# A change to a kernel

A Trainium2 kernel in raw Bass. Each change is traced through the code before it is run; then its result is given, and at the end why.

## The inputs

From the reference program:

~~~python
D_MODEL = 1024
BATCH = 1
SEQ = 256
DEPTH = 2
CHUNK = 64
N_A_LAYERS = DEPTH // 2
N_B_LAYERS = DEPTH - N_A_LAYERS
RWKV_HEAD = 64
RWKV_HEADS = D_MODEL // RWKV_HEAD
DECAY_LORA = 64
A_LORA = 64
GATE_LORA = 160
LNX_EPS = 64e-5
DA_HEAD_DIM = 64
DA_HEADS = D_MODEL // (2 * DA_HEAD_DIM)
DA_V_DIM = 2 * DA_HEAD_DIM
ROPE_DIM = DA_HEAD_DIM // 4
ROPE_THETA = 500000.0
Q_BLOCK = 128
SUBLN_EPS = 1e-5
D_FF = ((8 * D_MODEL + 3 * 256 - 1) // (3 * 256)) * 256
NORM_EPS = 1e-6
DEPTH_2 = 1
GRID_W = 64
CTX_LEN = 256
HG_DIM = 128
HG_WIDTH = D_MODEL // 2
HG_HEADS = HG_WIDTH // HG_DIM
MLP_WIDTH = D_MODEL - HG_WIDTH
MLP_HEADS = 4
MLP_DIM = MLP_WIDTH // MLP_HEADS
MLP_CHUNK = 128
SCAN_CHUNK = 32
MIX_WIDTH = HG_WIDTH + MLP_WIDTH
PROJ_WIDTH = 5 * HG_WIDTH + 2 * MLP_WIDTH
D_FF_2 = 2816
CONV_W = 3
EPS = 1e-6
_drawn_inputs = setup_inputs
def setup_inputs(seed=0):
    out = dict(first_inputs(seed))
    for name, value in second_inputs(seed + 1).items():
        if name != "x":
            out[name + "_2"] = value
    return out
def setup_inputs(seed=0):
    import zlib
    import numpy as np
    out = dict(_drawn_inputs(seed))
    spreads = {}
    factors = {'rw_w1': 3.411,
     'rw_w2': 3.428,
     'rw_lnx_w': 4.044,
     'kv_g': 3.62,
     'k_norm_g': 5.536,
     'da_q_norm_g': 5.339,
     'da_lam_q2': 3.422,
     'da_subln_g': 5.789,
     'ctx_2': 8.0,
     'c_ctx_2': 8.0,
     'b_ada_2': 3.47,
     'norm_mix_2': 2.689,
     'norm_ffn_2': 2.844,
     'hg_norm_2': 6.037,
     'sgu_norm_g_2': 4.995,
     'sgu_norm_b_2': 8.0,
     'b_spatial_2': 5.621,
     'conv_b_2': 8.0}
    for name, (base, spread) in spreads.items():
        noise = np.random.default_rng([zlib.crc32(name.encode()), seed]).standard_normal(out[name].shape)
        drawn = base * np.exp(spread * noise) if base else spread * noise
        out[name] = __import__('jax').numpy.asarray(drawn.astype(out[name].dtype))
    for name, factor in factors.items():
        out[name] = (out[name] * factor).astype(out[name].dtype)
    return out
~~~

## The kernel

This version passes the check below. Parts that the changes do not touch are left out, as marked.

~~~python
import concourse.bass as bass
from concourse import mybir
from contextlib import ExitStack
import math
import numpy as np
F32 = mybir.dt.float32
F32R = mybir.dt.float32r
I32 = mybir.dt.int32
ALU = mybir.AluOpType
ACT = mybir.ActivationFunctionType
AXX = mybir.AxisListType.X
P = 128
D = 1024
KT = D // P
S = 256
TT = S // P
CH = 64
FF = 2816
FT = FF // P
# ... lines 20 to 27 left out
CHUNK = KT * 512
HALF = CHUNK // 2
RING = 5
SHARED = ("gu0", "gu2")
# ... lines 32 to 37 stand in the diff
        ("conv_b", FT), ("conv_w", 9 * FT), ("b_ada", 48), ("c", 16)]
CONS = [("ident", P), ("ones", P), ("head_sum", P), ("right_left", LEV * P), ("left_right", LEV * P), ("score_mask", 4 * P), ("rope_swap", P), ("cos", S), ("sin", S), ("chunk_mask", 3 * P)]
ROWS = [("sgu_g", 512), ("sgu_b", 512), ("b_spatial", 512), ("lam", 256)]
def offsets(table):
    at, out = 0, {}
# ... lines 43 to 49 left out
W_AT, N_WIDE = offsets([("lora1", 1), ("lora2", 1), ("k", 2), ("r", 2), ("v", 2), ("o", 2), ("gu0", 11), ("kv", 4), ("aq", 2),
# ... lines 51 to 53 left out
def stream():
# ... lines 55 to 76 stand in the diff
N_ADA = W_AT["ada"][1]
def unit_shape(stage, i):
# ... lines 79 to 85 stand in the diff
def build(nc, wide, down, x_t, ctx_t, cols, cons, rows, w_sp, out):
    with ExitStack() as ctx:
# ... lines 88 to 96 left out
        def sem(name):
            if name not in sems:
                sems[name] = ctx.enter_context(nc.semaphore(name))
            return sems[name]
        ring = sb("ring", [P, RING, HALF])
        high = sb("high", [P, HIGHS, HALF], F32R)
        resid = sb("resid", [P, KT, S])
        col = sb("col", [P, NCOL])
        con = sb("con", [P, NCON])
        buf = [sb(f"buf{i}", [P, KT, S]) for i in range(12)]
# ... lines 107 to 110 left out
        part = [rounded(f"part{i}", f"buf{i}", [P, KT, S]) for i in range(12)]
        banks = [ctx.enter_context(nc.psum_tensor(f"bank{i}", [P, 512], F32)) for i in range(NBANK)]
# ... lines 113 to 123 left out
            return work[:, 0, 1 + ROW_AT[name][0] // 512, :]
# ... lines 125 to 136 stand in the diff
            mids[0] += 1
            unit_end[UNIT_NO[(stage, i, half)]] = ("unit_used", mids[0])
        def unit_job(stage, i, half, key):
            unit_end[UNIT_NO[(stage, i, half)]] = key
        def plan_proj(name):
            for c in range(2):
                for j in range(2):
                    place((name, 2 * c + j))
                    unit_job(name, c, j, (name, 2 * c + j))
        def plan_tokens(stage, c, keys):
            for key in keys:
# ... lines 148 to 165 stand in the diff
            place(("l1", i))
        unit_job("lora1", 0, 0, ("l1", 3))
        unit_job("lora1", 0, 1, ("l1", 3))
        for j in range(4):
            place(("l2g", j))
        for cb in range(KT):
# ... lines 172 to 199 left out
        for n in ("ymean", "yvar"):
            for j in range(4):
# ... lines 202 to 212 stand in the diff
        for n in ("aksum", "aqsum"):
# ... lines 214 to 232 left out
        for j in (2, 3):
# ... lines 234 to 249 stand in the diff
                plan_tokens("in", d, [("in", d, 0), ("in", d, 1)])
# ... lines 251 to 268 left out
        for name in ("go", "gsum", "z"):
            for j in range(2):
# ... lines 271 to 279 stand in the diff
        slot_full = [sem(f"slot_full{r}") for r in range(RING)]
        def bank_of(key):
            return banks[jobs[key][0]]
        def wait_full(eng, key):
            b, use = jobs[key]
            eng.wait_ge(full[b], use + 1)
        def wait_freed(eng, key):
            b, use = jobs[key]
            eng.wait_ge(free[b], use + 1)
        def wait_unit(eng, u):
            end = unit_end[u]
            if end[0] == "unit_used":
                eng.wait_ge(sem("unit_used"), end[1])
            else:
                wait_full(eng, end)
# ... lines 295 to 299 left out
        class Lane:
            def __init__(self, eng, name):
                self.eng, self.sem, self.n = eng, sem(name), 0
            def go(self, ins):
                self.n += 1
                ins.then_inc(self.sem, 1)
# ... lines 306 to 350 left out
        av_tok = buf[5][:, :, :].rearrange("p (t a) b -> p t (a b)", t=TT)
        turn_t = buf[8]
        prob = buf[7][:, :, :].rearrange("p (w i q) n -> p w i (q n)", w=2, i=2)
# ... lines 354 to 364 stand in the diff
            return buf[8][:, 4 + 2 * (f % 2):6 + 2 * (f % 2), :].rearrange("p a b -> p (a b)")[:, 0:6 * 66].rearrange("p (r c) -> p r c", c=66)
# ... lines 366 to 382 left out
        ada = tiny[:, 0:96].rearrange("p (e c) -> p e c", c=2)
# ... lines 384 to 403 left out
        def load_x(eng, j):
            eng.dma_start(resid[:, 2 * j:2 * j + 2, :], x_t[:, 2 * j:2 * j + 2, :]).then_inc(sem(f"x_in{j}"), 16)
        with nc.Block() as block:
            @block.sync
            def _(sp):
# ... lines 409 to 414 left out
                for u, (stage, i, half, which, at) in enumerate(UNITS):
                    if u == RING:
                        sp.dma_start(con[:, first:NCON], cons[:, first:NCON]).then_inc(sem("masks_in"), 16)
# ... lines 418 to 427 stand in the diff
                    sp.dma_start(out[:, t, :], resid[:, t, :]).then_inc(sem("out_done"), 16)
                sp.wait_ge(sem("out_done"), 16 * KT)
            @block.tensor
            def _(pe):
                mm = nc.tensor.matmul
                def open_bank(key):
                    b, use = jobs[key]
                    if use > 0:
                        pe.wait_ge(free[b], use)
                    return banks[b]
                def close(ins, key):
                    ins.then_inc(full[jobs[key][0]], 1)
                def arrived(stage, i, half):
                    u = UNIT_NO[(stage, i, half)]
                    pe.wait_ge(sem("unit_low"), u + 1)
                    if stage in SHARED:
                        pe.wait_ge(sem("unit_low_rest"), FT * SHARED.index(stage) + 2 * i + half + 1)
                    return unit_views(u)[1:]
                def split_mm(bank, lhs, rhs, start, stop):
                    (al, ah), (bl, bh) = lhs, rhs
                    mm(bank, ah, bh, start=start, stop=False)
                    mm(bank, ah, bl, start=False, stop=False)
                    return mm(bank, al, bh, start=False, stop=stop)
# ... lines 451 to 454 left out
                def norm(n):
# ... lines 456 to 475 left out
                def tokens(stage, i, keys, x, first, which=(0, 1)):
                    for half in which:
# ... lines 478 to 488 left out
                        if not half:
                            last.then_inc(sem("unit_used"), 1)
# ... lines 491 to 495 left out
                def gate_up(n, c):
                    for i in range(2):
                        w = arrived(f"gu{n}", c, i)
                        key = ("gu", n, 2 * c + i)
# ... lines 500 to 521 stand in the diff
                wl0, wl1 = arrived("lora1", 0, 0), arrived("lora1", 0, 1)
                for i, (c0, m, src) in enumerate([(0, 64, 1), (64, 64, 2), (128, 128, 3), (256, 32, 3)]):
                    bank = open_bank(("l1", i))
                    for kt in range(KT):
                        wait_part(f"mix{src}", kt)
# ... lines 527 to 559 left out
                for pair in PAIRS:
                    for g in pair:
                        for c in range(2):
                            for hd in range(2):
                                key = ("sc", g, 2 * c + hd)
                                bank = open_bank(key)
                                part = slice(hd * CH, hd * CH + CH)
# ... lines 567 to 671 left out
                def ada_sum(c):
                    pe.wait_ge(sem("ada_read"), 2 * c + 2)
                    bank = open_bank(("ada", c))
                    for i in range(4):
                        for which in range(2 if c < 4 else 1):
# ... lines 677 to 691 stand in the diff
                for i, name in enumerate(("aksum", "aqsum")):
# ... lines 693 to 731 left out
                sum_heads(2)
# ... lines 733 to 740 stand in the diff
                            tri = const("score_mask", (0, 2)[d] * P)
                            for t in range(TT):
                                bank = open_bank(("csum", d, t))
# ... lines 744 to 748 left out
                    if c == 7:
                        pe.wait_ge(sem("ctx_k"), 1)
                        for d in range(2):
                            bank = open_bank(("cstate", d))
                            for h in range(HG):
                                for t in range(TT):
# ... lines 755 to 761 stand in the diff
# ... lines 762 to 821 left out
                for j in range(2):
                    bank = open_bank(("z", j))
                    for i in range(2):
                        h = 2 * j + i
                        for t in range(TT):
                            last = mm(bank[:, i * S + t * P:i * S + (t + 1) * P], vv_x[:, t, h * P:(h + 1) * P], wsp[:, h * P:(h + 1) * P],
                                      start=True, stop=True)
# ... lines 829 to 837 stand in the diff
# ... lines 838 to 840 left out
                def release(ins, key):
                    ins.then_inc(free[jobs[key][0]], 1)
                def split_to(n):
                    while done[0] < min(n, len(UNITS)):
                        u = done[0]
                        wait_slot(eng, u)
                        if u >= HIGHS:
                            wait_unit(eng, u - HIGHS)
# ... lines 849 to 851 left out
                def ahead(stage, i, half):
                    split_to(UNIT_NO[(stage, i, half)] + HIGHS + 1)
# ... lines 854 to 859 left out
                def square(n, src, j):
                    act_(piece(NORM_SQ[n], j), piece(src, j), ACT.Square).then_inc(sem("norm_sq"), 1)
                def root(n):
                    wait_full(eng, ("norm", n))
                    act_(rstd[:, :], bank_of(("norm", n))[:, 0:S], ACT.Ln, scale=1.0 / D, bias=eps_norm).then_inc(free[jobs[("norm", n)][0]], 1)
                    wait_freed(eng, ("norm", n))
                    act_(rstd[:, :], rstd[:, :], ACT.Exp, scale=-0.5).then_inc(sem("norm_root"), 1)
                def norm(n, src):
# ... lines 868 to 881 left out
                def rsqrt_of(jobs_out, n, eps, signal):
                    for key, dst in jobs_out:
                        wait_full(eng, key)
                        release(act_(dst, bank_of(key)[:, :], ACT.Ln, scale=1.0 / n, bias=eps), key)
                    for key, dst in jobs_out:
# ... lines 887 to 915 stand in the diff
# ... lines 916 to 972 left out
                for pair in PAIRS:
# ... lines 974 to 978 left out
                    for what in ("q0", "sa0", "q1", "sa1", "yt"):
                        for g in pair:
                            key = (what, g)
                            wait_full(eng, key)
                            if what == "yt":
                                dst, src = y_t[:, g, :], bank_of(key)[:, 0:S]
                            else:
                                i = {"q0": 0, "sa0": 1, "q1": 3}.get(what)
                                dst = work[:, g % 2, 3, 0:P] if i is None else work[:, g % 2, 0, i * P:(i + 1) * P]
                                src = bank_of(key)[:, 0:P]
# ... lines 989 to 1006 left out
                ffn(0)
                eng.wait_ge(sem("ctx_in"), 16)
# ... lines 1009 to 1016 stand in the diff
# ... lines 1017 to 1069 left out
                def context_gates(c):
                    if c == 1:
                        for d in range(2):
                            for t in range(TT):
                                wait_freed(eng, ("ctx", d, t))
                        act_(ck, cf, ACT.Sigmoid, scale=-1.0).then_inc(sem("gate_k"), 1)
# ... lines 1076 to 1087 stand in the diff
                        eng.dma_start(wsp, w_sp).then_inc(sem("wsp_in"), 16)
# ... lines 1089 to 1151 left out
                for j in range(2):
                    wait_freed(eng, ("go", j))
# ... lines 1154 to 1161 left out
                def gelu_of(f):
                    eng.wait_ge(sem("conv_done"), f + 1)
                    act_(gate_tmp(f), gate_tmp(f), ACT.Gelu).then_inc(sem("gate"), 1)
                for f in range(FT):
                    key = ("gu", 2, f)
                    wait_full(eng, key)
                    if f >= 2:
# ... lines 1169 to 1175 stand in the diff
                    if f >= 1:
# ... lines 1177 to 1185 stand in the diff
                own = Lane(pool, "pool_own")
# ... lines 1187 to 1190 left out
                for pair in PAIRS:
                    for l in range(LEV):
                        for g in pair:
# ... lines 1194 to 1203 left out
                                wait_full(pool, ("y", g, l - 1))
# ... lines 1205 to 1219 stand in the diff
                        pool.wait_ge(sem("ada_read"), n - 1)
                    pool.dma_start(ada_w(half), wide[W_AT["ada"][0] + c][:, HALF * half:HALF * (half + 1)].rearrange("p (k n) -> p k n", n=512))\
                        .then_inc(sem(f"ada_in{half}"), 16)
# ... lines 1223 to 1233 stand in the diff
                        load_ada(n)
                act_low_part(0, FT - 1)
                for f in range(FT):
                    act_low_part(1, f)
                add = nc.gpsimd.tensor_tensor
                pool.wait_ge(sem("sums_ready"), 1)
                for l in range(LEV + 1):
# ... lines 1241 to 1249 left out
                    own.step(add(pr, pr, sl[:, :, 0:1].to_broadcast([P, n, b]), ALU.add))
                    add(sl, sl, sr[:, :, 0:1].to_broadcast([P, n, b]), ALU.add).then_inc(sem("sums_ready"), 1)
                    pool.wait_ge(sem("sums_ready"), l + 2)
# ... lines 1253 to 1263 stand in the diff
                own = Lane(eng, "dve_own")
                v = nc.vector
                done = [0]
                def release(ins, key):
                    ins.then_inc(free[jobs[key][0]], 1)
# ... lines 1269 to 1277 left out
                def ahead(stage, i, half):
                    split_to(UNIT_NO[(stage, i, half)] + HIGHS + 1)
# ... lines 1280 to 1285 left out
                def emit(ins, kt):
                    if kt % 2:
                        ins.then_inc(sem("part_raw"), 1)
# ... lines 1289 to 1298 left out
                def add_resid(name):
                    for j in range(4):
# ... lines 1301 to 1303 left out
                        release(v.tensor_tensor(piece(resid, j), piece(resid, j), bank_of(key)[:, :], ALU.add), key)
                    for j in range(4):
# ... lines 1306 to 1324 stand in the diff
                    for f in range(FT):
# ... lines 1326 to 1331 stand in the diff
                eng.wait_ge(sem("col_in"), 16)
                eng.wait_ge(sem("con_in"), 16)
                own.go(v.tensor_scalar(one_minus_ka, pcol("k_a", 0, 8), -1.0, 1.0, ALU.mult, ALU.add))
# ... lines 1335 to 1368 left out
                for kt in range(KT):
                    ins = v.tensor_scalar(kk_t[:, kt, :], k_t[:, kt, :], pcol("k_k", kt), None, ALU.mult)
                    own.go(ins) if kt < KT - 1 else ins.then_inc(sem("kk_ready"), 1)
# ... lines 1372 to 1376 left out
                for j in range(4):
# ... lines 1378 to 1383 left out
                    eng.sem_inc(sem("kk_floor"), 1)
# ... lines 1385 to 1429 left out
                for pair in PAIRS:
# ... lines 1431 to 1437 left out
                    for g in pair:
                        nm, x, xt, y = (work[:, g % 2, i, :].rearrange("p (j n) -> p j n", j=4) for i in range(4))
                        eng.wait_ge(sem(f"nm_ready{g % 2}"), LEV * (g // 2) + 1)
                        v.tensor_tensor(x, nm, spread(ident, [P, 4, P]), ALU.add).then_inc(sem("x_ready"), 1)
# ... lines 1442 to 1476 left out
                for j in range(4):
                    eng.sem_inc(free[jobs[("ymean", j)][0]], 1)
# ... lines 1479 to 1492 left out
                def modulation(n):
# ... lines 1494 to 1497 left out
                    if c >= 2 and not half:
                        wait_full(eng, ("ada", c - 2))
                    acc = ada_acc(c)
                    both = range(2 if c < 4 else 1)
                    for k in range(KT // 2):
                        kt = KT // 2 * half + k
                        for which in both:
                            s_ = silu_c[:, kt, which:which + 1]
                            if kt == 0:
                                ins = v.tensor_scalar(acc[:, which, :], ada_w(half)[:, k, :], s_, None, ALU.mult)
                            else:
                                ins = v.scalar_tensor_tensor(acc[:, which, :], ada_w(half)[:, k, :], s_, acc[:, which, :], ALU.mult, ALU.add)
                            if k == KT // 2 - 1 and which == both[-1]:
                                ins.then_inc(sem("ada_read"), 1)
# ... lines 1512 to 1524 left out
                def modulated(src, name, i, which, part):
                    for j in range(4):
# ... lines 1527 to 1532 left out
                        for kt in (2 * j, 2 * j + 1):
                            emit(v.tensor_scalar(value_of(name)[:, kt, :], value_of(name)[:, kt, :], ada[:, 8 * part + kt, which:which + 1], None,
                                                 ALU.add), kt)
                    low_piece(name, 3)
# ... lines 1537 to 1548 stand in the diff
                norm_root(2)
                modulated(ctx_r, "hc", 2, 1, 0)
                down_resid(0, plain_add)
                wait_freed(eng, ("ada", 11))
                gain_of(0, 0, 1, "norm_mix")
# ... lines 1554 to 1559 stand in the diff
                own.step(v.tensor_tensor(lam_tmp, lam4[:, :, 0, :], lam4[:, :, 1, :], ALU.mult))
                v.tensor_reduce(lam_t, lam_tmp, AXX, ALU.add).then_inc(sem("lam_in"), 1)
                own.go(v.tensor_scalar(sub_col, pcol("subln"), 1.0 - LAM_INIT, None, ALU.mult))
# ... lines 1563 to 1571 left out
                def rope(i):
# ... lines 1573 to 1581 left out
                    v.tensor_tensor(flat(z), flat(z), flat(turn_t), ALU.add).then_inc(sem("roped"), 1)
# ... lines 1583 to 1647 left out
                def side1(f):
# ... lines 1649 to 1659 left out
                    if c == 6:
                        for d in range(2):
                            for t in range(TT):
                                wait_freed(eng, ("csum", d, t))
                        v.tensor_tensor(ck, ck, cf, ALU.mult).then_inc(sem("ctx_k"), 1)
                ffn(1, "g_ffn1", side1)
# ... lines 1666 to 1671 stand in the diff
                for d in range(2):
                    for t in range(TT):
# ... lines 1674 to 1689 left out
                v.tensor_tensor(qd_t[:, 0:4, :], k_x[:, 0:4, :], k_x[:, 4:8, :], ALU.add).then_inc(sem("diag_ready"), 1)
                q_v = lambda b: q_x.rearrange("p h (n r b) -> p (h n) r b", r=2, b=b)
                def level_weights(l):
                    b = 1 << l
                    eng.wait_ge(sem("wgt_exp"), 2 * l + 2)
                    for d in range(2):
                        wl, wr = halves(wgt[l % 2], d, b)
# ... lines 1697 to 1699 left out
                        ins = v.tensor_tensor(wr, wr, right, ALU.mult)
                        own.go(ins) if d == 0 else ins.then_inc(sem("wgt_ready"), 1)
# ... lines 1702 to 1744 left out
                v.tensor_scalar(bna[:, :, 1:2], bna[:, :, 1:2], NORM_EPS, None, ALU.add).then_inc(sem("vv_var"), 1)
# ... lines 1746 to 1753 left out
                v.tensor_tensor(vv_x, vv_x, spread(prow("sgu_b"), [P, TT, 512]), ALU.add).then_inc(sem("vv_ready"), 1)
# ... lines 1755 to 1762 left out
                for j in range(2):
                    key = ("z", j)
                    wait_full(eng, key)
                    for i in range(2):
                        h = 2 * j + i
                        dst = mix_t[:, HG + h, :].rearrange("p (t n) -> p t n", t=TT)
                        ins = v.tensor_tensor(dst, bank_of(key)[:, i * S:(i + 1) * S].rearrange("p (t n) -> p t n", t=TT),
# ... lines 1770 to 1776 left out
                for j in range(4):
# ... lines 1778 to 1780 left out
                    for i in range(2):
                        kt = 2 * j + i
                        ins = v.scalar_tensor_tensor(resid[:, kt, :], bank_of(key)[:, i * S:(i + 1) * S], ada[:, 16 + kt, 0:1], resid[:, kt, :],
# ... lines 1784 to 1790 left out
                for f in range(FT):
# ... lines 1792 to 1795 left out
                    for n, (i, j) in enumerate(TAPS):
# ... lines 1797 to 1799 left out
                        ins = v.scalar_tensor_tensor(acc, view, pcol("conv_w", 9 * f + n), acc, ALU.mult, ALU.add)
# ... lines 1801 to 1806 stand in the diff
                norm_root(7)
                for kt in range(KT):
                    v.scalar_tensor_tensor(resid[:, kt, :], resid[:, kt, :], pcol("norm_final", kt), rstd[:, :], ALU.mult, ALU.mult)\
# ... lines 1810 to 1820 left out
    rope, half = CH // 4, CH // 8
# ... lines 1822 to 1836 left out
    return np.ascontiguousarray(np.concatenate([np.asarray(z[n], np.float32) for n, _ in CONS], 1))
# ... lines 1838 to 1841 left out
def wide_chunks(w):
    w = np.asarray(w)
    n = w.shape[1] // 512
    return w.reshape(KT, P, n, 512).transpose(2, 1, 0, 3).reshape(n, P, CHUNK)
def pair_chunks(w):
# ... lines 1847 to 1854 stand in the diff
    l1 = np.concatenate([g["rw_w1"][0], g["rw_a1"][0], g["rw_g1"][0]], 1)
    lora1[0, :, 0:KT * 288] = l1.reshape(KT, P, 288).transpose(1, 0, 2).reshape(P, -1)
# ... lines 1857 to 1859 left out
    wide = [lora1, lora2.reshape(1, P, CHUNK)]
# ... lines 1861 to 1864 left out
    down = [down_chunks(g["ffn_w_down"][0]), down_chunks(g["ffn_w_down"][1]), down_chunks(g["w_down_2"][0])]
# ... lines 1866 to 1868 left out
    cols = {"g_mix0": g["g_mix"][0], "g_mix1": g["g_mix"][1], "g_ffn0": g["g_ffn"][0], "g_ffn1": g["g_ffn"][1], "mu": g["rw_mu"][0],
# ... lines 1870 to 1873 left out
    cols = {n: by_channel(v) for n, v in cols.items()}
# ... lines 1875 to 1893 left out
~~~

## The check

Each version is built for the chip and then run in the instruction-level simulator with its race detector on. The run must end, and the outputs must be finite and agree with the reference within bounds. A version can fail by a data race, a semaphore race, a deadlock, NaN or inf, wrong values, a read of memory that it has not written, or a refusal by the build. The simulator fills memory that was never written with NaN and refuses most reads of bytes that still belong to an earlier tile.

## Change 1, to the kernel above

~~~diff
--- before.py
+++ after.py
@@ -32,6 +32,10 @@
 DVE_SHARE = 6
 HIGHS = 3
 NBANK = 8
+PAIR_N = FT // 2
+LAG = 2
+ACTS = 8
+FFN_BANKS = (4, 5, 6, 7)
 COLS = [("g_mix0", 8), ("g_mix1", 8), ("g_ffn0", 8), ("g_ffn1", 8), ("mu", 48), ("w0", 8), ("a0", 8),
         ("k_k", 8), ("k_a", 8), ("r_k", 8), ("lnx_w", 8), ("lnx_b", 8), ("kv_g", 8), ("norm_mix", 8),
         ("norm_ffn", 8), ("norm_final", 8), ("k_norm", 1), ("q_norm", 1), ("subln", 1), ("hg_norm", 4),
@@ -55,22 +59,24 @@
     out = []
     def wide(stage, n, name=None, first=0):
         out.extend((stage, i, half, "wide", W_AT[name or stage][0] + first + i) for i in range(n) for half in range(2))
-    def down(n):
-        out.extend((f"dn{n}", i, half, "down", KT * n + i) for i in range(KT) for half in range(2))
-    for stage, n in (("k", 2), ("lora1", 1), ("r", 2), ("v", 2), ("o", 2), ("gu0", 11)):
+    def ffn(n):
+        for c in range(PAIR_N):
+            out.extend((f"gu{n}", c, half, "wide", W_AT[f"gu{n}"][0] + c) for half in range(2))
+            if c >= LAG:
+                out.append((f"dn{n}", c - LAG, 0, "down", PAIR_N * n + c - LAG))
+        out.extend((f"dn{n}", c, 0, "down", PAIR_N * n + c) for c in range(PAIR_N - LAG, PAIR_N))
+    for stage, n in (("k", 2), ("lora1", 1), ("r", 2), ("v", 2), ("o", 2)):
         wide(stage, n)
-    down(0)
+    ffn(0)
     wide("ak", 2, "kv")
     wide("aq", 2)
     wide("av", 2, "kv", 2)
     wide("ctx", 3, "in")
     wide("awo", 2)
-    wide("gu1", 11)
-    down(1)
+    ffn(1)
     out.extend(("in", i, half, "wide", W_AT["in"][0] + c) for i, c in enumerate(IN_ORDER) for half in range(2))
     wide("mo", 2)
-    wide("gu2", 11)
-    down(2)
+    ffn(2)
     return out
 UNITS = stream()
 UNIT_NO = {unit[:3]: u for u, unit in enumerate(UNITS)}
@@ -79,7 +85,7 @@
     if stage == "lora1":
         return KT // 2, 288
     if stage[:2] == "dn":
-        return FT // 2, P
+        return 2, D
     if stage in ("v", "av", "ctx") or (stage == "in" and i in IN_TOKENS):
         return KT // 2, 512
     return KT, S
@@ -125,12 +131,13 @@
         ident = const("ident")
         jobs = {}
         uses = [0] * NBANK
-        order = []
-        def place(key):
-            b = len(order) % NBANK
+        turn = {}
+        def place_at(key, b):
             jobs[key] = (b, uses[b])
             uses[b] += 1
-            order.append(key)
+        def place(key, among=tuple(range(NBANK))):
+            turn[among] = turn.get(among, -1) + 1
+            place_at(key, among[turn[among] % len(among)])
         unit_end = {}
         mids = [0]
         def unit_mid(stage, i, half):
@@ -148,18 +155,22 @@
                 place(key)
             unit_mid(stage, c, 0)
             unit_job(stage, c, 1, keys[-1])
-        def plan_gu(n, c):
-            for i in range(2):
-                place(("gu", n, 2 * c + i))
-                unit_job(f"gu{n}", c, i, ("gu", n, 2 * c + i))
-        def plan_down(n, after_first=()):
-            for cb in range(KT):
-                if cb == 1:
-                    for key in after_first:
-                        place(key)
-                place(("dn", n, cb))
-                unit_mid(f"dn{n}", cb, 0)
-                unit_job(f"dn{n}", cb, 1, ("dn", n, cb))
+        def plan_ffn(n, after_gate=lambda c: (), after_first=()):
+            for c in range(PAIR_N):
+                for i in range(2):
+                    place(("gu", n, 2 * c + i), FFN_BANKS)
+                    unit_job(f"gu{n}", c, i, ("gu", n, 2 * c + i))
+                for key in after_gate(c):
+                    place(key, FFN_BANKS)
+                if c == LAG:
+                    for j in range(KT // 2):
+                        place_at(("dn", n, j), j)
+                if c >= LAG:
+                    unit_mid(f"dn{n}", c - LAG, 0)
+            for key in after_first:
+                place(key, FFN_BANKS)
+            for c in range(PAIR_N - LAG, PAIR_N):
+                unit_job(f"dn{n}", c, 0, ("dn", n, KT // 2 - 1))
         place(("norm", 0))
         plan_proj("k")
         for i in range(4):
@@ -202,11 +213,7 @@
                 place((n, j))
         plan_proj("o")
         place(("norm", 1))
-        for c in range(11):
-            plan_gu(0, c)
-            if c >= 1:
-                place(("ada", c - 1))
-        plan_down(0, (("ada", 10), ("ada", 11), ("norm", 2)))
+        plan_ffn(0, lambda c: [("ada", c - 1)] if c >= 1 else (), (("ada", 10), ("ada", 11), ("norm", 2)))
         place(("norm", 3))
         plan_proj("ak")
         plan_proj("aq")
@@ -234,16 +241,8 @@
             place(("aosum", j))
         plan_proj("awo")
         place(("norm", 4))
-        for c in range(11):
-            plan_gu(1, c)
-            if c == 4:
-                for d in range(2):
-                    for t in range(TT):
-                        place(("csum", d, t))
-            if c == 7:
-                for d in range(2):
-                    place(("cstate", d))
-        plan_down(1)
+        plan_ffn(1, lambda c: [("csum", d, t) for d in range(2) for t in range(TT)] if c == 4 else
+                 [("cstate", d) for d in range(2)] if c == 7 else ())
         place(("norm", 5))
         def plan_in(d):
             if d in IN_TOKENS:
@@ -271,9 +270,7 @@
                 place((name, j))
         plan_proj("mo")
         place(("norm", 6))
-        for c in range(11):
-            plan_gu(2, c)
-        plan_down(2)
+        plan_ffn(2)
         place(("norm", 7))
         full = [sem(f"bank_full{b}") for b in range(NBANK)]
         free = [sem(f"bank_free{b}") for b in range(NBANK)]
@@ -354,11 +351,14 @@
         Q_COLS = [slice(0, P), slice(P, 3 * P)]
         prob_t = buf[8][:, :, :].rearrange("p (w a) n -> p w (a n)", w=2)
         def act_value(f):
-            return buf[2 + f // 8][:, f % 8, :]
+            return buf[2][:, f % ACTS, :]
         def act_low(f):
-            return part[2 + f // 8][:, f % 8, :]
+            return part[2][:, f % ACTS, :]
         def act_high(f):
-            return part[5 + f // 8][:, f % 8, :]
+            return part[5][:, f % ACTS, :]
+        def wait_act_slot(eng, n, f):
+            if f >= ACTS:
+                wait_unit(eng, UNIT_NO[(f"dn{n}", (f - ACTS) // 2, 0)])
         def gate_tmp(f):
             return buf[8][:, f % 4, :]
         def grid(f):
@@ -418,10 +418,12 @@
                     if u >= RING:
                         wait_unit(sp, u - RING)
                     k, n = unit_shape(stage, i)
-                    if n == S:
+                    if which == "down":
+                        src = down[at].rearrange("p (k n) -> p k n", n=n)
+                    elif n == S:
                         src = wide[at].rearrange("p (k n) -> p k n", k=KT)[:, :, n * half:n * (half + 1)]
                     else:
-                        src = (wide if which == "wide" else down)[at][:, k * n * half:k * n * (half + 1)].rearrange("p (k n) -> p k n", n=n)
+                        src = wide[at][:, k * n * half:k * n * (half + 1)].rearrange("p (k n) -> p k n", n=n)
                     sp.dma_start(unit_views(u)[0], src).then_inc(slot_full[u % RING], 16)
                 for t in range(KT):
                     sp.wait_ge(sem("out_ready"), t + 1)
@@ -500,22 +502,40 @@
                         bank = open_bank(key)
                         columns(bank[:, 0:S], w, 0, f"ffn{n}", c + i == 0)
                         close(columns(bank[:, S:2 * S], w, P, f"ffn{n}", False), key)
-                def down_proj(n, after_first=lambda: None):
+                def down_tile(n, f, cb, w):
+                    bank = banks[jobs[("dn", n, cb // 2)][0]][:, cb % 2 * S:(cb % 2 + 1) * S]
+                    wl, wh = (z[:, f % 2, cb * P:(cb + 1) * P] for z in w)
+                    mm(bank, wh, act_high(f), start=f == 0 and cb % 2 == 0, stop=False, skip_group_check=True)
+                    mm(bank, wh, act_low(f), start=False, stop=False, skip_group_check=True)
+                    return mm(bank, wl, act_high(f), start=False, stop=f == FT - 1, skip_group_check=True)
+                def down_pair(n, c):
+                    w = arrived(f"dn{n}", c, 0)
+                    if c == 0:
+                        for j in range(KT // 2):
+                            open_bank(("dn", n, j))
+                    for f in (2 * c, 2 * c + 1):
+                        pe.wait_ge(sem("act_ready"), FT * n + f + 1)
+                        for cb in range(KT):
+                            last = down_tile(n, f, cb, w)
+                    last.then_inc(sem("unit_used"), 1)
+                def feed_forward(n, after_gate=lambda c: None, after_first=lambda: None):
+                    for c in range(PAIR_N):
+                        gate_up(n, c)
+                        after_gate(c)
+                        if c >= LAG:
+                            down_pair(n, c - LAG)
+                    w = [arrived(f"dn{n}", c, 0) for c in range(PAIR_N - LAG, PAIR_N)]
                     for cb in range(KT):
                         if cb == 1:
                             after_first()
-                        bank = open_bank(("dn", n, cb))
-                        for half in range(2):
-                            w = arrived(f"dn{n}", cb, half)
-                            for k in range(FT // 2):
-                                f = FT // 2 * half + k
-                                if cb == 0:
-                                    pe.wait_ge(sem("act_ready"), FT * n + f + 1)
-                                last = split_mm(bank[:, 0:S], [z[:, k, :] for z in w], (act_low(f), act_high(f)), f == 0, f == FT - 1)
-                            if half:
-                                close(last, ("dn", n, cb))
-                            else:
-                                last.then_inc(sem("unit_used"), 1)
+                        for f in range(FT - 2 * LAG, FT):
+                            if cb == 0:
+                                pe.wait_ge(sem("act_ready"), FT * n + f + 1)
+                            last = down_tile(n, f, cb, w[f // 2 - PAIR_N + LAG])
+                        if cb % 2:
+                            close(last, ("dn", n, cb // 2))
+                        else:
+                            last.then_inc(sem("down_even"), 1)
                 pe.wait_ge(sem("con_in"), 16)
                 norm(0)
                 project("k", "mix0")
@@ -677,15 +697,11 @@
                             last = mm(bank[:, 2 * i + which:2 * i + which + 1], ada_acc(c)[:, which, i * P:(i + 1) * P], one_col,
                                       start=True, stop=True)
                     close(last, ("ada", c))
-                for c in range(11):
-                    gate_up(0, c)
-                    if c >= 1:
-                        ada_sum(c - 1)
                 def rest_of_context():
                     ada_sum(10)
                     ada_sum(11)
                     norm(2)
-                down_proj(0, rest_of_context)
+                feed_forward(0, lambda c: ada_sum(c - 1) if c >= 1 else None, rest_of_context)
                 norm(3)
                 project("ak", "hkv")
                 project("aq", "hq")
@@ -733,8 +749,7 @@
                 sum_heads(3)
                 project("awo", "ao")
                 norm(4)
-                for c in range(11):
-                    gate_up(1, c)
+                def context_states(c):
                     if c == 4:
                         pe.wait_ge(sem("ctx_log"), 1)
                         for d in range(2):
@@ -755,7 +770,7 @@
                                     last = mm(bank[:, h * P:(h + 1) * P], k_c[:, d, t, h * P:(h + 1) * P], v_c[:, t, h * P:(h + 1) * P],
                                               start=t == 0, stop=t == TT - 1)
                             close(last, ("cstate", d))
-                down_proj(1)
+                feed_forward(1, context_states)
                 norm(5)
                 def in_proj(d):
                     if d in IN_TOKENS:
@@ -829,9 +844,7 @@
                     close(last, ("z", j))
                 project("mo", "mix")
                 norm(6)
-                for c in range(11):
-                    gate_up(2, c)
-                down_proj(2)
+                feed_forward(2)
                 norm(7)
             @block.scalar
             def _(eng):
@@ -887,29 +900,29 @@
                         wait_freed(eng, key)
                         act_(dst, dst, ACT.Exp, scale=-0.5).then_inc(sem(signal), 1)
                 def gate_high(n, f):
-                    eng.wait_ge(sem("act_raw"), FT * n + f + 1)
+                    wait_freed(eng, ("gu", n, f))
+                    wait_act_slot(eng, n, f)
                     act_(act_high(f), act_value(f), ACT.Copy).then_inc(sem("act_high"), 1)
                 def ffn(n, between=lambda c: None):
                     for f in range(FT):
                         key = ("gu", n, f)
                         wait_full(eng, key)
                         if f >= 4:
-                            eng.wait_ge(sem("act_raw"), FT * n + f - 3)
+                            wait_freed(eng, ("gu", n, f - 4))
                         act_(gate_tmp(f), bank_of(key)[:, 0:S], ACT.Silu).then_inc(sem("gate"), 1)
                         ahead(f"gu{n}", f // 2, f % 2)
                         gate_high(n, f)
                         if f % 2:
                             between(f // 2)
+                            if f // 2 >= LAG:
+                                ahead(f"dn{n}", f // 2 - LAG, 0)
                 def down(n, norm_no):
-                    for cb in range(KT + 2):
-                        if cb < KT:
-                            for half in range(2):
-                                ahead(f"dn{n}", cb, half)
-                        if cb % 2 == 0 and cb >= 2:
-                            for done_ in (cb - 2, cb - 1):
-                                wait_freed(eng, ("dn", n, done_))
-                            square(norm_no, resid, cb // 2 - 1)
+                    for j in range(KT // 2):
+                        wait_freed(eng, ("dn", n, j))
+                        square(norm_no, resid, j)
                     root(norm_no)
+                    for c in range(PAIR_N - LAG, PAIR_N):
+                        ahead(f"dn{n}", c, 0)
                 for j in (0, 1):
                     load_x(eng, j)
                 eng.dma_start(col[:, :], cols).then_inc(sem("col_in"), 16)
@@ -1009,8 +1022,6 @@
                 eng.wait_ge(sem("ada_read"), 2 * N_ADA)
                 for j in range(4):
                     square(2, ctx_r, j)
-                for half in range(2):
-                    ahead("dn0", 0, half)
                 root(2)
                 parts("hc")
                 down(0, 3)
@@ -1076,12 +1087,12 @@
                         eng.wait_ge(sem("gate_abs"), 1)
                         own.step(act_(c_log, c_log, ACT.Exp, scale=-1.0))
                         act_(c_log, c_log, ACT.Ln, bias=one_col).then_inc(sem("gate_log1p"), 1)
-                    if c == 5:
+                    if c == 4:
                         for d in range(2):
                             for t in range(TT):
                                 wait_full(eng, ("csum", d, 1))
                                 release(act_(f_c[:, d, t, :], bank_of(("csum", d, t))[:, :], ACT.Exp), ("csum", d, t))
-                    if c == 8:
+                    if c == 7:
                         for d in range(2):
                             wait_full(eng, ("cstate", d))
                             release(act_(state[:, d, :], bank_of(("cstate", d))[:, :], ACT.Copy), ("cstate", d))
@@ -1169,7 +1180,7 @@
                         eng.wait_ge(sem("conv_done"), f - 1)
                     act_(grid(f)[:, 1:5, 1:65], bank_of(key)[:, S:2 * S].rearrange("p (r c) -> p r c", c=64), ACT.Copy).then_inc(sem("grid_in"), 1)
                     if f >= 4:
-                        eng.wait_ge(sem("act_raw"), FT * 2 + f - 3)
+                        wait_freed(eng, ("gu", 2, f - 4))
                     act_(gate_tmp(f), bank_of(key)[:, S:2 * S], ACT.Identity, scale=pcol("conv_w", 9 * f + TAPS.index((1, 1))),
                          bias=pcol("conv_b", f)).then_inc(sem("tap_in"), 1)
                     ahead("gu2", f // 2, f % 2)
@@ -1177,9 +1188,12 @@
                         gelu_of(f - 1)
                     if f >= 2:
                         gate_high(2, f - 2)
+                    if f % 2 and LAG <= f // 2 < PAIR_N - 1:
+                        ahead("dn2", f // 2 - LAG, 0)
                 gelu_of(FT - 1)
                 gate_high(2, FT - 2)
                 gate_high(2, FT - 1)
+                ahead("dn2", PAIR_N - 1 - LAG, 0)
                 down(2, 7)
             @block.gpsimd
             def _(pool):
@@ -1205,15 +1219,18 @@
                             nc.gpsimd.tensor_tensor(nm, scores[g % 2][:, :, 0:P], spread(const("right_left", l * P), [P, 4, P]),
                                                     ALU.mult).then_inc(sem(f"nm_ready{g % 2}"), 1)
                 def act_low_part(n, f):
-                    key = ("gu", n, f)
                     pool.wait_ge(sem("act_high"), FT * n + f + 1)
                     nc.gpsimd.tensor_tensor(act_low(f), act_value(f), act_high(f).bitcast(F32), ALU.subtract).then_inc(sem("act_ready"), 1)
-                    pool.sem_inc(free[jobs[key][0]], 1)
                 def low_rest(stage, f):
                     u = UNIT_NO[(stage, f // 2, f % 2)]
                     pool.wait_ge(sem("unit_high"), u + 1)
                     raw, low, hi = (z[:, DVE_SHARE:KT, :] for z in unit_views(u))
                     nc.gpsimd.tensor_tensor(low, raw, hi.bitcast(F32), ALU.subtract).then_inc(sem("unit_low_rest"), 1)
+                rests = [0]
+                def rests_to(stage, u):
+                    while rests[0] < FT and UNIT_NO[(stage, rests[0] // 2, rests[0] % 2)] - HIGHS <= u:
+                        low_rest(stage, rests[0])
+                        rests[0] += 1
                 def load_ada(n):
                     c, half = n // 2, n % 2
                     if c >= 1:
@@ -1223,11 +1240,9 @@
                 wait_full(pool, ("norm", 1))
                 load_ada(0)
                 load_ada(1)
-                for f in range(HIGHS):
-                    low_rest("gu0", f)
+                rests_to("gu0", UNIT_NO[("gu0", 0, 0)] - 1)
                 for f in range(FT):
-                    if f + HIGHS < FT:
-                        low_rest("gu0", f + HIGHS)
+                    rests_to("gu0", UNIT_NO[("gu0", f // 2, f % 2)])
                     if f >= 1:
                         act_low_part(0, f - 1)
                     for n in ([f + 2] if f < 20 else [22, 23] if f == 20 else []):
@@ -1253,11 +1268,10 @@
                 for j in range(2):
                     wait_full(pool, ("go", j))
                 nc.gpsimd.memset(buf[8][:, 4:8, :].rearrange("p a b -> p (a b)"), 0.0).then_inc(sem("pads_zero"), 1)
-                for f in range(HIGHS):
-                    low_rest("gu2", f)
+                rests[0] = 0
+                rests_to("gu2", UNIT_NO[("gu2", 0, 0)] - 1)
                 for f in range(FT):
-                    if f + HIGHS < FT:
-                        low_rest("gu2", f + HIGHS)
+                    rests_to("gu2", UNIT_NO[("gu2", f // 2, f % 2)])
                     act_low_part(2, f)
             @block.vector
             def _(eng):
@@ -1306,19 +1320,25 @@
                         wait_freed(eng, (name, j))
                 def down_resid(n, add):
                     for cb in range(KT):
-                        key = ("dn", n, cb)
-                        for half in range(2):
-                            ahead(f"dn{n}", cb, half)
-                        wait_full(eng, key)
-                        release(add(cb, bank_of(key)[:, 0:S]), key)
-                    for cb in range(KT):
-                        wait_freed(eng, ("dn", n, cb))
+                        key = ("dn", n, cb // 2)
+                        if cb % 2:
+                            wait_full(eng, key)
+                        else:
+                            eng.wait_ge(sem("down_even"), 4 * n + cb // 2 + 1)
+                        ins = add(cb, bank_of(key)[:, cb % 2 * S:(cb % 2 + 1) * S])
+                        release(ins, key) if cb % 2 else own.go(ins)
+                    for j in range(KT // 2):
+                        wait_freed(eng, ("dn", n, j))
+                def down_ahead(n):
+                    for c in range(PAIR_N - LAG, PAIR_N):
+                        ahead(f"dn{n}", c, 0)
                 def plain_add(cb, bank):
                     return v.tensor_tensor(resid[:, cb, :], resid[:, cb, :], bank, ALU.add)
                 def gated(n, f, cols):
                     key = ("gu", n, f)
                     eng.wait_ge(sem("gate"), FT * n + f + 1)
-                    v.tensor_tensor(act_value(f), gate_tmp(f), bank_of(key)[:, cols], ALU.mult).then_inc(sem("act_raw"), 1)
+                    wait_act_slot(eng, n, f)
+                    release(v.tensor_tensor(act_value(f), gate_tmp(f), bank_of(key)[:, cols], ALU.mult), key)
                 def ffn(n, gname, between=lambda c: None):
                     norm_root((1, 4)[n])
                     norm_apply(resid, f"ffn{n}", lambda kt: pcol(gname, kt))
@@ -1326,6 +1346,8 @@
                         ahead(f"gu{n}", f // 2, f % 2)
                         gated(n, f, slice(S, 2 * S))
                         between(f)
+                        if f % 2 and f // 2 >= LAG:
+                            ahead(f"dn{n}", f // 2 - LAG, 0)
                 for ap, value in ((one_col, 1.0), (eps_lnx, LNX_EPS), (eps_sub, SUBLN_EPS)):
                     own.go(v.memset(ap, value))
                 v.memset(eps_norm, NORM_EPS).then_inc(sem("eps_ready"), 1)
@@ -1537,12 +1559,10 @@
                 def side0(f):
                     for n in ([f] if f < 20 else [2 * f - 20, 2 * f - 19]):
                         modulation(n)
-                    if f % 2 and f >= 5:
+                    if f % 2 == 0 and f >= 4:
                         modulation_out(f // 2 - 2)
                 ffn(0, "g_ffn0", side0)
                 modulation_out(9)
-                for half in range(2):
-                    ahead("dn0", 0, half)
                 modulation_out(10)
                 modulation_out(11)
                 gain_of(2, 1, 1, "norm_mix")
@@ -1554,6 +1574,7 @@
                 gain_of(1, 0, 4, "norm_ffn")
                 norm_root(3)
                 norm_apply(resid, "hkv", lambda kt: pcol("kv_g", kt))
+                down_ahead(0)
                 norm_apply(resid, "hq", lambda kt: pcol("g_mix1", kt))
                 eng.wait_ge(sem("lam_rows_in"), 16)
                 lam4 = prow("lam").rearrange("p (a b n) -> p a b n", a=2, b=2)
@@ -1666,6 +1687,7 @@
                 down_resid(1, plain_add)
                 norm_root(5)
                 modulated(resid, "hx", 0, 0, 0)
+                down_ahead(1)
                 for d in range(2):
                     for j in range(2):
                         ahead("in", d, j)
@@ -1801,6 +1823,8 @@
                         own.step(ins) if n < 8 else ins.then_inc(sem("conv_done"), 1)
                     if f >= 1:
                         gated(2, f - 1, slice(0, S))
+                    if f % 2 and f // 2 >= LAG:
+                        ahead("dn2", f // 2 - LAG, 0)
                 gated(2, FT - 1, slice(0, S))
                 down_resid(2, lambda cb, bank: v.scalar_tensor_tensor(resid[:, cb, :], bank, ada[:, 40 + cb, 0:1], resid[:, cb, :],
                                                                      ALU.mult, ALU.add))
@@ -1847,8 +1871,8 @@
     w = np.asarray(w).reshape(KT, P, 2, FT // 2, 2, P)
     return w.transpose(3, 1, 0, 4, 2, 5).reshape(FT // 2, P, CHUNK)
 def down_chunks(w):
-    w = np.asarray(w).reshape(FT, P, KT, P)
-    return w.transpose(2, 1, 0, 3).reshape(KT, P, FT * P)
+    w = np.asarray(w).reshape(PAIR_N, 2, P, D)
+    return w.transpose(0, 2, 1, 3).reshape(PAIR_N, P, 2 * D)
 def layout(x):
     g = {k: np.asarray(v) for k, v in x.items()}
     lora1 = np.zeros((1, P, CHUNK), np.float32)
~~~

### Trace

1. The hunks in order.
- Constants: `PAIR_N` = 11, `LAG` = 2, `ACTS` = 8, `FFN_BANKS` = banks 4 to 7.
- `stream()`: gate units interleave with one `dn` unit per pair, shape (2, 1024), which is 2048 floats = `HALF`.
- `place`, `place_at`, `plan_ffn`: `gu`, `ada`, `csum`, `cstate` and `norm 2` rotate over banks 4 to 7. `("dn", n, j)` is pinned to bank j.
- `act_value/low/high`: 8-slot rings in `buf[2]`, `part[2]`, `part[5]`, plus `wait_act_slot`.
- SP: source view for `down`.
- PE: `down_tile`, `down_pair`, `feed_forward`, new semaphore `down_even`.
- ACT: `act_raw` waits become `wait_freed`. `down` is reworked. The `csum` and `cstate` reads move to c = 4 and 7.
- Pool: the `gu` release is removed and `rests_to` is added.
- DVE: `down_resid`, `down_ahead`, `gated` releases the bank, `modulation_out` parity changes.
- Host: `down_chunks` becomes [11, 128, 2048].

2. Layout. `down[at]` viewed as `p k n` holds row f = 2c+k of the weight, and `wl, wh = z[:, f % 2, cb*P:(cb+1)*P]` picks that row. At n=1, c=3, `at` = 14, inside 33 chunks. `which == "down"` is tested first on SP. The indices agree.

3. Two groups in one bank. `down_tile` writes `[:, cb % 2 * S:(cb % 2 + 1) * S]` of bank `cb // 2`, with `start=f == 0 and cb % 2 == 0`. At f=0, cb=0 clears the bits of bank 0 and writes columns 0:256. cb=1 finds columns 256:512 clear and overwrites. From f=1 both accumulate. The Trainium skill, "PSUM — Partial Sum Buffer", lists this idiom: a start flag on the first matmul only, disjoint columns. No other job lands on banks 0 to 3 during the FFN, because everything else uses `FFN_BANKS`. The sums are sound, and `skip_group_check=True` is set on all three matmuls.

4. Activation ring. Slot f % 8 is rewritten for f=8 after `wait_unit` on `dn` pair (8−8)//2 = 0, which ends at `unit_used`, incremented by the last matmul of `down_pair(n, 0)`. For f=21 the pair is 6, and pairs 0 to 8 carry `unit_mid`. That matmul follows `act_ready`, so the earlier reads of `act_value` are done too. PE issues pair 0 right after `gate_up(2)`, needing only f=0,1. `wait_act_slot` in `gated` and `gate_high` closes the overwrite.

5. Bank rotation in FFN 0. The order over banks 4 to 7 is gu0→4, gu1→5, gu2→6, gu3→7, ada0→4, gu4→5, gu5→6, ada1→7, gu6→4. `open_bank(gu6)` needs ada0 freed. DVE runs `modulation_out(0)` at f=4, after `gated(0, 4)`, which needs gu4, issued before gu6. With the old parity (f=5) it would also precede gu6. `ada_sum(0)` needs `ada_read` ≥ 2, given at f=1. `ada_sum(9)` needs 20, given at f=19, and `modulation_out(8)` at f=20 frees the bank for later jobs. No cycle appears.

6. Unit lookahead. Relative unit numbers: gu00=0 to gu21=5, dn0=6, gu30=7, gu31=8, dn1=9. `ahead` at unit U splits up to U+3, waiting on the end of unit U at most. At f=5 (U=5) ACT splits to gu31, waiting for gu21 full. Then `ahead("dn", 0, 0)` splits unit 9, waiting for the end of `down_pair(0)`, which needs `act_ready` 2, long since reachable. At f=6 (U=7) unit 10 waits for gu30 full, and PE has unit 7 split already. At f=21, `ahead("dn", 8, 0)` splits dn9, dn10 and the first `ak` unit. SP's load of that `ak` unit waits for the unit five before it, gu(10,0). The tail's `arrived` calls are therefore met. The bodies of the DVE `split_to` and of `parts` are left out.

7. FFN 1 side jobs. At c=4: gu8→b, gu9→b+1, then four `csum` jobs fill all four banks. csum(1,0) needs gu8 freed and csum(1,1) needs gu9 freed, both from DVE `gated`. ACT reads them in `between(4)` after `gate_high(1, 9)`. `wait_full(eng, ("csum", d, 1))` covers t=0 as well, since matmuls finish in order. The lines that increment `ctx_log` are left out. `ctx_k` rises at DVE c==6, before PE's c==7 wait. This closes on the printed lines.

8. FFN 2. DVE `gated(2, f−1)` comes after conv f, which needs gu f full. gu f needs gu f−4 freed, given earlier. Pool `act_low_part(2, f)` follows `rests_to`, which needs `unit_high` up to gu f plus 3. At f=5 that is unit 8, split by ACT at f=5. ACT at f=7 runs `gate_high(2, 5)` and then `ahead("dn2", 1, 0)`, which needs `act_ready` for f=2,3 only. The chain advances.

9. The tail and `down_even`. In `feed_forward` the tail loops over `cb`:
- cb=0: f=18 to 21, 12 matmuls into bank 0 columns 0:256, then `last.then_inc(sem("down_even"), 1)`.
- cb=1: `after_first()`, then 12 matmuls into bank 0 columns 256:512, then `close`.

The counts are right: four increments per FFN, and DVE waits for `4 * n + cb // 2 + 1`, so 1 to 4 at n=0 and 9 to 12 at n=2.

Does DVE read a bank while PE still writes it? For even cb DVE does only `eng.wait_ge(sem("down_even"), ...)` and then `add(cb, bank_of(key)[:, 0:S])` on all 128 partitions. PE has no wait on that read before the odd cb. `open_bank` for `dn` ran only at `c == 0`, and `free` of the bank rises only on the odd `release`. Take n=1, where `after_first` is empty. DVE finishes `ffn(1, ...)`, whose last waits precede the tail, and blocks at `down_even` ≥ 5. PE completes cb=0, the semaphore reaches 5, and PE streams 12 matmuls of 256 columns into bank 0 while DVE reads columns 0:256 of bank 0. The same holds for cb=2/3, 4/5 and 6/7 on banks 1 to 3.

At n=0 the cb=0 read comes after `norm_root(2)` on DVE. PE issues `norm(2)` inside `after_first`, immediately before the cb=1 matmuls, and nothing printed orders those matmuls against the read. The same PSUM page says a TensorE write and a VectorE read on one bank × quadrant collide even at disjoint columns, and that the guard must be per bank. The read and the write share a bank, on every quadrant, with no order between them.

10. Remaining places. ACT `square(norm_no, resid, j)` waits `wait_freed(("dn", n, j))`, which the odd add increments. The even add's completion goes to `own`, and the odd add follows it on the same queue. This is a possible finding but comes later than step 9's. The removed pool `sem_inc(free...)` is replaced by `release` in `gated`, so each `gu` job still frees once. ACT's Silu read of the bank precedes it through `gate`. In FFN 2 the ACT bank reads precede `gate` as well.

11. Weighing. Layout, flags, rings and counts close in steps 2 to 8, and no deadlock was found before the first tail. The unordered pair in step 9 stands on every schedule: the DVE read after `down_even` against the PE writes for the odd column block of the same bank. It first arises in `down_resid(0, plain_add)` and overlaps in time most plainly at n=1. The forecast is a data race reported as a PSUM bank conflict.

Verdict before the run: it fails with a data race (chance of passing: 22 in 100).

### Result

The version failed with a data race.

~~~text
PsumBankConflict: PSUM bank conflict (core 0): DVE READ(bank0) and the earlier PE WRITE(bank0) both use PSUM bank 0, partitions 0-31, and nothing orders them: the earlier instruction is PE instruction #3320 and engine DVE is only synchronized with PE instructions through #3308.
Prior Instruction I-4530 :  PE Matmult out=[dt.float32@bank0_set+256:[[512, 128], [1, 256]]] in=[dt.float32r@part5_75_set+1280:[[2048, 128], [1, 256]], dt.float32r@ring_r_69_set+1152:[[10240, 128], [1, 128]]] start_tensor_calc=False stop_tensor_calc=True tile_size=(128, 128) tile_position=(0, 0)  update:S[bank_full0]++1
Current Instruction I-13638 : DVE TensorTensor wait:S[down_even]>=1 out=[dt.float32@resid_51_set:[[2048, 128], [1, 256]]] in=[dt.float32@resid_51_set:[[2048, 128], [1, 256]], dt.float32@bank0_set:[[512, 128], [1, 256]]] op=AluOpType.add  update:S[dve_own]++1
~~~

## Trying a fix

Step 9 found this fault. The prior instruction, PE #3320, is the closing write of cb=1 at `bank0_set+256`; I-13638 is the cb=0 add after `down_even` >= 1, and #3308 is the last cb=0 matmul, twelve earlier. The even read must wait for the bank's close.

~~~diff
--- before.py
+++ after.py
@@ -535,6 +535,4 @@
                         if cb % 2:
                             close(last, ("dn", n, cb // 2))
-                        else:
-                            last.then_inc(sem("down_even"), 1)
                 pe.wait_ge(sem("con_in"), 16)
                 norm(0)
@@ -1322,8 +1320,5 @@
                     for cb in range(KT):
                         key = ("dn", n, cb // 2)
-                        if cb % 2:
-                            wait_full(eng, key)
-                        else:
-                            eng.wait_ge(sem("down_even"), 4 * n + cb // 2 + 1)
+                        wait_full(eng, key)
                         ins = add(cb, bank_of(key)[:, cb % 2 * S:(cb % 2 + 1) * S])
                         release(ins, key) if cb % 2 else own.go(ins)
~~~

Both adds of a pair now wait for `bank_full`, raised by the last matmul into that bank, so no PE write remains unordered before either read. No cycle follows: at n=0 the side jobs PE needs before cb=1 are served by DVE before `down_resid`, and the tail needs no down bank freed. The remaining risk is a second fault in the rings, the unit lookahead or FFN 2, which the first message could have hidden. Chance of passing: 76 in 100.

The patched version passed the check.

The pass confirms the `wait_full` order; the patched version was not run on a chip. It cures the fault and gives up the even add overlapping the odd block's matmuls. The try misreads "#3308 is the last cb=0 matmul": at n=0 `ada_sum(10)`, `ada_sum(11)` and `norm(2)` come between, so the instruction before the twelve cb=1 matmuls is likely the last of `norm(2)`, whose body is left out. The dropped increment had no other waiter printed.

## Why change 1 failed

The rule comes from the Trainium skill, "PSUM — Partial Sum Buffer": a TensorE write and a VectorE read on one bank and quadrant at the same time collide even at disjoint columns. The kernel before the change gave each `cb` its own job and read it after `wait_full`.

A chip would be harmed where the accesses overlap in time: a collision error and mostly wrong reads. Overlap is likeliest at n=1 and n=2, where `after_first` is empty.

The trace in hindsight. The forecast was right. Step 9 decided it, naming the pair the message reports.

Step 4's "PE issues pair 0 right after `gate_up(2)`" is false at n=0, where `ada_sum(1)` comes between. Its wait for `ada_read` >= 4 is met by DVE's side job at f=3, so the conclusion stands.

Step 6 errs in "`ahead("dn", 8, 0)` splits dn9, dn10 and the first `ak` unit". The `gu` aheads at f=20 and f=21 already split dn9 and dn10, so only the `ak` unit is new; the conclusion stands.

Steps 6 and 7 rested on left-out lines: the DVE `split_to`, `parts`, `ctx_log` and the `c` of `side1`.

Step 10's doubt about `square` after the even add concerns lines the patched version keeps. The checker accepted them; the rest of `Lane` is left out.

To carry over. When a change packs two matmul outputs into one PSUM bank, check how the read of the first half is ordered against the writes of the second. Where they share a bank and a quadrant, the read must wait for the last of those writes, or those writes must wait for the read; a wait for the read's own columns is not enough.
